# A change to a kernel

A Trainium2 kernel in Tile. Each change is traced through the code before it is run; then its result is given, and at the end why.

## The inputs

From the reference program:

~~~python
D_MODEL = 1024
BATCH = 1
SEQ = 256
DEPTH = 2
HEAD_DIM = 64
MIX_HEADS = 12
MIX_WIDTH = MIX_HEADS * HEAD_DIM
MEM_HEADS = 4
MEM_WIDTH = MEM_HEADS * HEAD_DIM
MEM_LEN = 256
CONV_WIDTH = 3
ROPE_DIM = HEAD_DIM // 4
ROPE_THETA = 500000.0
MOBA_BLOCK = 256
MOBA_TOPK = 3
MOBA_Q_CHUNK = 16
D_FF = 2816
N_EXPERTS = 8
TOP_K = 2
LN_EPS = 1e-5
N_A_LAYERS = DEPTH // 2
N_B_LAYERS = DEPTH - N_A_LAYERS
N_DENSE = (DEPTH + 1) // 2
N_MOE = DEPTH // 2
DEEPNORM_ALPHA = float((2 * DEPTH) ** 0.25)
DEEPNORM_BETA = float((8 * DEPTH) ** -0.25)
ATTN_SCALE = HEAD_DIM ** -0.5
kernel_name = 'hybrid_shortconv_moba_yoco_deepnorm_moe'
_drawn_inputs = setup_inputs
def setup_inputs(seed: int = 0) -> dict:
    key = jax.random.key(seed)
    ks = jax.random.split(key, 20)
    f32 = jnp.float32
    def nrm(k, shape, scale):
        return jax.random.normal(k, shape, f32) * scale
    x = nrm(ks[0], (BATCH, SEQ, D_MODEL), 1.0)
    mem = nrm(ks[1], (BATCH, MEM_LEN, D_MODEL), 1.0)
    offset = jax.random.randint(ks[2], (BATCH, 1), 0, 1024, dtype=jnp.int32)
    positions = offset + jnp.arange(SEQ, dtype=jnp.int32)[None, :]
    w_in_a = nrm(ks[3], (N_A_LAYERS, D_MODEL, 3 * MIX_WIDTH + MEM_WIDTH), D_MODEL ** -0.5)
    conv_a = nrm(ks[4], (N_A_LAYERS, CONV_WIDTH, MIX_WIDTH), CONV_WIDTH ** -0.5)
    w_q_b = nrm(ks[5], (N_B_LAYERS, D_MODEL, MIX_WIDTH + MEM_WIDTH), D_MODEL ** -0.5)
    w_kv_shared = nrm(ks[6], (D_MODEL, 2 * MIX_WIDTH), D_MODEL ** -0.5)
    w_mem_kv = nrm(ks[7], (DEPTH, D_MODEL, 2 * MEM_WIDTH), D_MODEL ** -0.5)
    w_o = nrm(ks[8], (DEPTH, MIX_WIDTH + MEM_WIDTH, D_MODEL), (MIX_WIDTH + MEM_WIDTH) ** -0.5 * DEEPNORM_BETA)
    ln1_g = 1.0 + nrm(ks[9], (DEPTH, D_MODEL), 0.02)
    ln1_b = nrm(ks[10], (DEPTH, D_MODEL), 0.02)
    ln2_g = 1.0 + nrm(ks[11], (DEPTH, D_MODEL), 0.02)
    ln2_b = nrm(ks[12], (DEPTH, D_MODEL), 0.02)
    w_gu_dense = nrm(ks[13], (N_DENSE, D_MODEL, 2 * D_FF), D_MODEL ** -0.5)
    w_down_dense = nrm(ks[14], (N_DENSE, D_FF, D_MODEL), D_FF ** -0.5 * DEEPNORM_BETA)
    w_router = nrm(ks[15], (N_MOE, D_MODEL, N_EXPERTS), D_MODEL ** -0.5)
    w_gu_moe = nrm(ks[16], (N_MOE, N_EXPERTS, D_MODEL, 2 * D_FF), D_MODEL ** -0.5)
    w_down_moe = nrm(ks[17], (N_MOE, N_EXPERTS, D_FF, D_MODEL), D_FF ** -0.5 * DEEPNORM_BETA)
    return {'x': x, 'mem': mem, 'positions': positions, 'w_in_a': w_in_a, 'conv_a': conv_a,
            'w_q_b': w_q_b, 'w_kv_shared': w_kv_shared, 'w_mem_kv': w_mem_kv, 'w_o': w_o,
            'ln1_g': ln1_g, 'ln1_b': ln1_b, 'ln2_g': ln2_g, 'ln2_b': ln2_b,
            'w_gu_dense': w_gu_dense, 'w_down_dense': w_down_dense, 'w_router': w_router,
            'w_gu_moe': w_gu_moe, 'w_down_moe': w_down_moe}
def setup_inputs(seed=0):
    import zlib
    import numpy as np
    out = dict(_drawn_inputs(seed))
    spreads = {}
    factors = {}
    for name, (base, spread) in spreads.items():
        noise = np.random.default_rng([zlib.crc32(name.encode()), seed]).standard_normal(out[name].shape)
        drawn = base * np.exp(spread * noise) if base else spread * noise
        out[name] = jnp.asarray(drawn.astype(out[name].dtype))
    for name, factor in factors.items():
        out[name] = (out[name] * factor).astype(out[name].dtype)
    return out
~~~

## The kernel

This version passes the check below. Parts that the changes do not touch are left out, as marked.

~~~python
from contextlib import ExitStack, contextmanager
import numpy as np
import concourse.bacc as _bacc
import concourse.bass as bass
import concourse.tile as tile
from concourse import mybir
from concourse._compat import with_exitstack
from concourse.bass_utils import run_bass_kernel_spmd
from concourse.masks import make_identity
F32 = mybir.dt.float32
F32R = mybir.dt.float32r
BF16 = mybir.dt.bfloat16
I32 = mybir.dt.int32
AF = mybir.ActivationFunctionType
OP = mybir.AluOpType
AX = mybir.AxisListType
P = 128
D = 1024
KT = 8
S = 256
TB = 2
HD = 64
MIX = 768
MEMW = 256
# ... lines 25 to 30 stand in the diff
SCALE = 0.125
OFF = 1000.0
INV_FREQ = (1.0, 0.1939227432012558, 0.03760603070259094, 0.007292664609849453, 0.0014142135623842478,
            0.00027424818836152554, 5.3182957344688475e-05, 1.0313385246263351e-05)
@with_exitstack
def trunk_kernel(ctx: ExitStack, tc: tile.TileContext, x, mem, positions, w_in_a, conv_a, w_q_b,
# ... lines 37 to 39 left out
    pool = lambda n, **k: tc.tile_pool(name=n, bufs=1, **k)
    const = ctx.enter_context(pool("const"))
    ring = ctx.enter_context(pool("ring"))
# ... lines 43 to 46 left out
    def banks(n=2):
        return [psum.tile([P, 512], F32, name="pa", tag="pa", bufs=4) for _ in range(n)]
    def bank():
        return psum.tile([P, 512], F32, name="pb", tag="pb", bufs=4)
    def mm(o, l, r, start, stop=True):
        nc.tensor.matmul(o, l, r, start=start, stop=stop, skip_group_check=True)
    class Stream:
        def __init__(self):
            self.specs, self.parts, self.raw = [], {}, {}
            self.pools, self.split_pools, self.home = [], [], {}
# ... lines 57 to 62 stand in the diff
            self.pools.append([pool, tag, bufs, 0])
            return self.pools[-1]
        def split_slots(self, pool, tag, bufs):
            self.split_pools.append([pool, tag, bufs, 0, bufs])
            return self.split_pools[-1]
        def retire(self, p):
            p[2] = 0
        def drop(self, p):
            assert p[2] == p[3] == 0
        def load(self, limit=None):
            while self.n_dma < min(len(self.specs), limit or len(self.specs)):
                free = [p for p in self.pools if p[3] < p[2]]
                if not free:
                    return
                p = free[0]
                p[3] += 1
# ... lines 79 to 85 stand in the diff
                else:
                    nc.sync.dma_start(raw[:, :n].rearrange("p (a b) -> p a b", a=dims[0]), src)
# ... lines 88 to 94 stand in the diff
            p[3] += 1
            self.home[self.n_hi] = p
            hi = p[0].tile([P, PC], F32R, name="hi", tag="hi" + p[1], bufs=p[2])
            nc.scalar.copy(hi[:, :n], raw[:, :n])
            self.parts[self.n_hi] = [hi[:, :n].rearrange("p (a b) -> p a b", a=self.specs[self.n_hi][1][0])]
            self.n_hi += 1
        def low(self):
            raw, n, p = self.raw.pop(self.n_lo)
            q = self.home[self.n_lo]
            lo = q[0].tile([P, PC], F32R, name="lo", tag="lo" + q[1], bufs=q[4])
            hi = self.parts[self.n_lo][0]
            v = lo[:, :n].rearrange("p (a b) -> p a b", a=hi.shape[1])
            (nc.gpsimd if self.spare > 0 else nc.vector).tensor_sub(
                v, raw[:, :n].rearrange("p (a b) -> p a b", a=hi.shape[1]), hi)
            self.spare -= 1
            self.parts[self.n_lo].append(v)
            self.n_lo += 1
            p[3] -= 1
            self.load()
        def pump(self):
            while not self.held:
# ... lines 116 to 122 stand in the diff
        def highs(self):
            while self.more():
                self.high()
        def step(self):
            if self.more():
                self.high()
                self.low()
        def lows(self):
            while self.n_lo < self.n_hi:
                self.low()
        def get(self, n=1):
            got = []
            for _ in range(n):
                while self.n_hi <= self.n_got:
                    self.high()
                while self.n_lo <= self.n_got:
                    self.low()
                got.append(self.parts.pop(self.n_got))
                self.n_got += 1
            return got
        def done(self):
# ... lines 144 to 156 stand in the diff
    def rows(w):
        return w.rearrange("(k p) c -> p k c", p=P)
    def split(hi, lo, src):
        nc.scalar.copy(hi, src)
        nc.vector.tensor_sub(lo, src, hi)
    identf = const.tile([P, P], F32, name="identf")
    make_identity(nc, identf)
# ... lines 164 to 167 left out
    xh = act.tile([P, KT, S], F32R, name="xh", tag="xh")
    xl = act.tile([P, KT, S], F32R, name="xl", tag="xl")
    def trans_split(src, hi, lo, tb, halves=(0, 1)):
        for h in halves:
            pt = bank()
            for i in range(4):
                nc.tensor.transpose(pt[:, i * P:(i + 1) * P], src[:, (4 * h + i) * P:(4 * h + i + 1) * P],
                                    identf)
            ptv = pt.rearrange("p (a b) -> p a b", a=4)
            split(hi[:, 4 * h:4 * h + 4, tb * P:(tb + 1) * P], lo[:, 4 * h:4 * h + 4, tb * P:(tb + 1) * P], ptv)
    def last(gen, tasks=(), every=1):
        tasks, v = list(tasks), None
        for i, v in enumerate(gen):
            if i % every == every - 1 and tasks:
                t = tasks.pop(0)
                if t:
                    t()
        for t in tasks:
            if t:
                t()
        return v
    def prod_ws(n, nb, ah, al):
        v = [b.rearrange("p (i t) -> p i t", i=2) for b in banks(nb // 2)]
        kt = 0
        for _ in range(n):
            w_hi, w_lo = st.get()[0]
            for k in range(w_hi.shape[1]):
                for i in range(nb):
                    w_h, w_l = w_hi[:, k, i * P:(i + 1) * P], w_lo[:, k, i * P:(i + 1) * P]
                    mm(v[i // 2][:, i % 2], w_h, ah[:, kt], start=(kt == 0 and i % 2 == 0))
                    mm(v[i // 2][:, i % 2], w_h, al[:, kt], start=False)
                    mm(v[i // 2][:, i % 2], w_l, ah[:, kt], start=False)
                kt += 1
                if k + 1 < w_hi.shape[1]:
# ... lines 202 to 204 left out
    def prod_ts(dst, piece, ah, al, kt0=0, first=True, done=True, late=False, outer=False):
        w_hi, w_lo = piece
        ks = range(w_hi.shape[1])
        terms = [[(k, a, w) for a, w in ((ah, w_hi), (ah, w_lo), (al, w_hi))] for k in ks]
        if late:
            terms = [[(k, ah, w) for w in (w_hi, w_lo)] for k in ks] + [[(k, al, w_hi) for k in ks]]
        dst = list(enumerate(dst))
        for part in [[d] for d in dst] if outer else [dst]:
            start = first
            for i, term in enumerate(terms):
                for k, a, w in term:
                    for j, d in part:
                        mm(d, a(kt0 + k), w[:, k, j * 512:j * 512 + d.shape[-1]], start=start)
                    start = False
                if i + 1 < len(terms):
                    yield
        if done:
            st.done()
        yield
# ... lines 224 to 230 left out
        for _ in range(3):
# ... lines 232 to 245 left out
    def ln_sums(dst, old, add):
        stats = small.tile([P, 2, 6], F32, name="ln_st", tag="ln_st", bufs=2)
        for h in range(2):
            sl = slice(h * 512, (h + 1) * 512)
# ... lines 250 to 264 left out
    def layer_norm(dst, old, add, gb, mid=None):
# ... lines 266 to 273 left out
    class Unit:
# ... lines 275 to 300 left out
        def transp(self):
            self.pt = []
            for h in range(2):
                ps = bank()
                for qb in range(2):
                    for kb in range(2):
                        if self.causal and kb > qb:
                            continue
                        nc.tensor.transpose(ps[:, kb * S + qb * P:kb * S + (qb + 1) * P],
                                            self.p[qb][0][:, h, kb * P:(kb + 1) * P], identf)
                t = self.pool.tile([P, 2, S], F32, name="probT", tag="probT", bufs=4)
                tf = t.rearrange("p k q -> p (k q)")
                e = nc.scalar.copy if h == 0 else nc.vector.tensor_copy
# ... lines 314 to 318 left out
                self.pt.append(t)
        def values(self):
            ps = bank()
            for kb in range(2):
                q0 = kb * P if self.causal else 0
                for h in range(2):
                    mm(ps[h * HD:(h + 1) * HD, q0:S], self.v[kb][:, h * HD:(h + 1) * HD],
                       self.pt[h][:, kb, q0:], start=(kb == 0))
            split(self.oh, self.ol, ps[:, :S])
    def cols(w, c0, n, ks=None):
        out, k = [], 0
        for q in ks or [PC // n] * (KT * n // PC):
            out.append((w[:, k:k + q, c0:c0 + n], (q, n)))
            k += q
        return out
    W_O_ORDER = ((0, 2, 6, 4), (6, 0, 2, 4))
    def wo_specs(l):
        return [(rows(w_o[l])[:, k:k + 2], (2, D)) for k in W_O_ORDER[l]]
# ... lines 337 to 339 left out
    NG = NF // 2
    TAIL = 3
    wm = [rows(w_mem_kv[l]) for l in range(2)]
    st.add(*cols(w_in, MIX, 512, (1, 1, 2, 2, 2)), *cols(w_in, MIX + 512, 512), *cols(w_in, MIX + 1024, 512))
    st.add(*cols(w_in, 3 * MIX, MEMW), *cols(wm[0], 0, MEMW), *cols(wm[0], MEMW, MEMW))
    st.add(*cols(w_in, 0, 512), *cols(w_in, 512, 256), *wo_specs(0), *cols(wm[1], 0, MEMW),
# ... lines 346 to 348 left out
    def down_spec(g):
        return (wd[:, 2 * g:2 * g + 2], (2, D))
    for g in range(NG):
        st.add(*up_specs(g))
        if 0 < g <= NG - TAIL:
            st.add(down_spec(g - 1))
    st.add(*[down_spec(g) for g in range(NG - TAIL, NG)])
# ... lines 356 to 362 stand in the diff
    def expert_up(e, c):
        f0, nf = CH[e][c]
        w, step = nf * P, PC // (2 * nf * P)
        return [(wgu[e][:, k:k + step, :, f0 * P:f0 * P + w], (step, 2, w)) for k in range(0, KT, step)]
    def expert_down(e, c):
        f0, nf = CH[e][c]
# ... lines 369 to 383 stand in the diff
    xt = res.tile([P, TB, D], F32, name="xt", tag="xt", bufs=2)
    for h in range(2):
        for tb in range(TB):
            nc.sync.dma_start(xt[:, tb, h * 512:(h + 1) * 512], x[0, tb * P:(tb + 1) * P, h * 512:(h + 1) * 512])
            if tb == 0:
                st.load(h + 1)
    st.load(4)
    mem_t = res.tile([P, TB, D], F32, name="xt", tag="xt", bufs=2)
    for h in range(2):
        for tb in range(TB):
            trans_split(xt[:, tb], xh, xl, tb, (h,))
            if tb == 0:
                st.high()
                st.lows()
    st.load()
    st.pump()
    mh = act.tile([P, KT, S], F32R, name="mh")
    ml = act.tile([P, KT, S], F32R, name="ml")
# ... lines 402 to 409 left out
    memT_h = conv.tile([P, KT, S], F32R, name="memT_h")
    memT_l = conv.tile([P, KT, S], F32R, name="memT_l")
    cw_in = conv.tile([18, P], F32, name="cw_in")
    nc.gpsimd.dma_start(cw_in, conv_a[0].rearrange("k (b p) -> (k b) p", p=P))
    nc.gpsimd.memset(zT[:, :, 0:2], 0.0)
    nc.gpsimd.memset(km[0:HD, :, 1, :], 0.0)
    nc.gpsimd.memset(km[HD:P, :, 0, :], 0.0)
# ... lines 417 to 424 stand in the diff
    before = const.tile([P, P], F32, name="before")
    nc.gpsimd.affine_select(before, ones, pattern=[[1, P]], compare_op=OP.is_gt, fill=0.0, base=0,
                            channel_multiplier=-1)
    lower = const.tile([P, TB, NE, NE], F32, name="lower")
    nc.gpsimd.memset(lower, 1.0)
    nc.gpsimd.affine_select(lower, lower, pattern=[[0, TB], [1, NE], [-1, NE]], compare_op=OP.is_gt, fill=0.0,
                            base=0, channel_multiplier=0)
    posi = const.tile([P, TB], I32, name="posi")
    nc.gpsimd.dma_start(posi, positions[0].rearrange("(t p) -> p t", p=P))
    def load_mem():
        for tb in range(TB):
            nc.sync.dma_start(mem_t[:, tb], mem[0, tb * P:(tb + 1) * P])
    v = last(prod_ws(5, 4, xh, xl), [None, None, load_mem])
    for h in range(2):
        nc.scalar.copy(cT[:, 2 * h:2 * h + 2], v[h])
    ptc = bank()
    nc.tensor.transpose(ptc[:, :18], cw_in, identf[:18, :18])
    nc.vector.tensor_copy(cw, ptc[:, :18])
    st.retire(raw1)
    v = last(prod_ws(2, 4, xh, xl))
    nc.scalar.copy(cT[:, 4:6], v[0])
    nc.vector.tensor_tensor(zT[:, 0:2, 2:], cT[:, 0:2], v[1], op=OP.mult)
    def conv_taps(i):
        nc.vector.tensor_scalar(yT[:, i], zT[:, i, 2:], cw[:, 12 + i:13 + i], None, op0=OP.mult)
        for k in (1, 0):
            nc.vector.scalar_tensor_tensor(yT[:, i], zT[:, i, k:k + S], cw[:, 6 * k + i:6 * k + i + 1],
                                           yT[:, i], op0=OP.mult, op1=OP.add)
    turns = [lambda tb=tb, h=h: trans_split(mem_t[:, tb], memT_h, memT_l, tb, (h,))
             for h in range(2) for tb in range(TB)]
    v = last(prod_ws(2, 4, xh, xl), turns, every=2)
    for h in range(2):
        nc.vector.tensor_tensor(zT[:, 2 + 2 * h:4 + 2 * h, 2:], cT[:, 2 + 2 * h:4 + 2 * h],
                                v[h], op=OP.mult)
    v = last(prod_ws(1, 2, xh, xl), [lambda: conv_taps(0), None, lambda: conv_taps(1), None, lambda: conv_taps(2)])
    nc.scalar.copy(qm, v[0])
    def mem_keys(tasks=()):
        v = last(prod_ws(1, 2, memT_h, memT_l), tasks)
        nc.scalar.copy(km[0:HD, :, 0, :], v[0][0:HD])
        nc.scalar.copy(km[HD:P, :, 1, :], v[0][HD:P])
    def mem_values(tasks=(), tasks2=()):
        pv = bank()
        pc = st.get()[0]
        for mb in range(2):
            sl = slice(mb * P, (mb + 1) * P)
            last(prod_ts([pv[:, mb * MEMW:(mb + 1) * MEMW]], pc, lambda k: memT_h[:, k, sl],
# ... lines 470 to 481 left out
    def gate_out(v, i0):
        for h in range(len(v)):
            sl = slice(i0 + 2 * h, i0 + 2 * h + 2)
# ... lines 485 to 492 left out
    def wo_prod(l, dst, pc, i, tb, done, **kw):
        k0 = W_O_ORDER[l][i]
        sl = slice(tb * P, (tb + 1) * P)
# ... lines 496 to 501 left out
    dst = [banks(), banks()]
    pcs = []
    for i in range(2):
        pcs += st.get()
        for tb in range(TB):
# ... lines 507 to 509 left out
        wo_prod(0, dst[0], pcs[i], i, 0, False, outer=(i == 3))
    st.lows()
    st.spare = 2
    layer_norm(x1[:, 0], xt[:, 0], dst[0], gb)
    for i in (2, 3):
        wo_prod(0, dst[1], pcs[i], i, 1, True, outer=(i == 3))
# ... lines 516 to 524 left out
    hT = {}
    dn = [[bank(), bank()] for tb in range(TB)]
    def up(g):
        v = last(prod_ws(2, 4, xh, xl))
        sg = ffn.tile([P, 2, S], F32, name="sg", tag="sg", bufs=2)
        hh = ffn.tile([P, 2, S], F32R, name="hh", tag="hh", bufs=TAIL + 1)
        hl = ffn.tile([P, 2, S], F32R, name="hl", tag="hl", bufs=TAIL + 1)
        nc.scalar.activation(sg, v[0], AF.Silu)
        nc.vector.tensor_tensor(sg, sg, v[1], op=OP.mult)
        split(hh, hl, sg)
        hT[g] = (hh, hl)
    def down(g, pc, tb, done, **kw):
        hh, hl = hT[g]
        sl = slice(tb * P, (tb + 1) * P)
        last(prod_ts(dn[tb], pc, lambda k: hh[:, k, sl], lambda k: hl[:, k, sl], first=(g == 0), done=done,
                     **kw))
# ... lines 541 to 567 left out
    for g in range(NG):
# ... lines 569 to 573 left out
        if 0 < g <= NG - TAIL:
            pc = st.get()[0]
            for tb in range(TB):
                down(g - 1, pc, tb, tb == 1)
    pcs = st.get(TAIL)
# ... lines 579 to 582 left out
    st.spare = 2
# ... lines 584 to 603 left out
    nc.gpsimd.affine_select(maskb, maskb, pattern=[[-1, P]], compare_op=OP.is_ge, fill=-1e30, base=0,
                            channel_multiplier=1)
    def token_prod(pt, pcs, tb, done=True, late=False):
        sl = slice(tb * P, (tb + 1) * P)
        for i, pc in enumerate(pcs):
            yield from prod_ts([pt[1][:, :MIX - 512] if i == 2 else pt[0]], pc, lambda k: xh[:, k, sl],
                               lambda k: xl[:, k, sl], kt0=4 * (i % 2), first=(i != 1), done=done and tb == 1,
                               late=(late and i == 0))
# ... lines 612 to 625 left out
    def turn_heads(t, tb, i0, n, keys):
        ps = bank()
# ... lines 628 to 630 left out
        sl = slice(tb * P, (tb + 1) * P)
# ... lines 632 to 639 left out
    pcs = st.get(3)
    for tb in range(TB):
        pt = banks()
        last(token_prod(pt, pcs, tb, late=(tb == 0)), [] if tb else [None] * 9 + [lambda: trans_split(x2[:, 1], xh, xl, 1)])
# ... lines 644 to 649 left out
    pcs = st.get(3)
    pt = banks()
    last(token_prod(pt, pcs, 0), [None, turn_task(kt, 1, 0, 4, True), None, turn_task(kt, 1, 4, 2, True), None,
                                  None, units[0].scores])
    qt[0] = rope(pt, 0)
    pt = banks()
    last(token_prod(pt, pcs, 1), [units[1].scores, None, units[0].transp, None, turn_task(qt, 0, 0, 4, False), None,
                                  turn_task(qt, 0, 4, 2, False), None, units[1].transp, None, units[0].values,
                                  None, units[1].values])
    qt[1] = rope(pt, 1)
    pcs = st.get(3)
    def value_rows(tb, tasks):
        pt = banks()
        last(token_prod(pt, pcs, tb), tasks)
        nc.scalar.copy(vb[:, tb, :512], pt[0])
        nc.vector.tensor_copy(vb[:, tb, 512:], pt[1][:, :MIX - 512])
    u = units[2:]
    st.spare = 8
# ... lines 668 to 671 left out
    dst = [banks(), banks()]
    pcs = st.get(1)
    u[3].scores()
    wo_prod(1, dst[0], pcs[0], 0, 0, False)
# ... lines 676 to 679 left out
    wo_prod(1, dst[1], pcs[0], 0, 1, True)
    pcs += st.get(1)
# ... lines 682 to 684 left out
    wo_prod(1, dst[0], pcs[1], 1, 0, False)
    u[3].values()
    u[4].transp()
    wo_prod(1, dst[1], pcs[1], 1, 1, True)
    pcs += st.get(2)
    u[5].transp()
    u[4].values()
    wo_prod(1, dst[0], pcs[2], 2, 0, False)
# ... lines 693 to 699 stand in the diff
    st.spare = 8
    layer_norm(x3[:, 0], x2[:, 0], dst[0], gb)
    wo_prod(1, dst[1], pcs[2], 2, 1, True)
# ... lines 703 to 727 stand in the diff
    moe = ctx.enter_context(pool("moe"))
# ... lines 729 to 743 stand in the diff
        nc.scalar.copy(xth[:, tb], x3[:, tb])
        (nc.vector if tb else nc.gpsimd).tensor_sub(xtl[:, tb], x3[:, tb], xth[:, tb])
    def select():
        other, own = lg[:, :, None, :].to_broadcast(T4), lg[:, :, :, None].to_broadcast(T4)
        nc.vector.tensor_tensor(g4, other, own, op=OP.is_gt)
        nc.vector.tensor_tensor(e4, other, own, op=OP.is_equal)
        nc.vector.tensor_tensor(e4, e4, lower, op=OP.mult)
        nc.vector.tensor_tensor(g4, g4, e4, op=OP.add)
        nc.vector.tensor_reduce(rank, g4, axis=AX.X, op=OP.add)
        nc.vector.tensor_scalar(sel, rank, 2.0, None, op0=OP.is_lt)
    def number():
        ps = bank()
        mm(ps[:, 0:NE], before, sel[:, 0], start=True)
        mm(ps[:, NE:2 * NE], ones, sel[:, 0], start=False)
# ... lines 758 to 795 stand in the diff
            mm(ps[:, :NE], ones, sel[:, tb], start=(tb == 0))
        nc.vector.tensor_reduce(mx, lg, axis=AX.X, op=OP.max)
        nc.vector.tensor_tensor(pe, lg, mx[:, :, None].to_broadcast(T3), op=OP.subtract)
        nc.scalar.activation(pe, pe, AF.Exp)
        nc.vector.tensor_tensor(pe, pe, sel, op=OP.mult)
        nc.vector.tensor_reduce(mx, pe, axis=AX.X, op=OP.add)
        nc.vector.reciprocal(mx, mx)
        nc.vector.tensor_tensor(gates, pe, mx[:, :, None].to_broadcast(T3), op=OP.mult)
# ... lines 804 to 967 stand in the diff
    z = ln_scale(mv, TB)
    for tb in range(TB):
        for f, sl in ((ln_apply_gpsimd, slice(896, D)), (ln_apply, slice(0, 448)), (ln_apply, slice(448, 896))):
            f(acc[:, tb], sl, mv[:, tb, 0:1], z[:, tb:tb + 1], gb)
            nc.sync.dma_start(out[0, tb * P:(tb + 1) * P, sl], acc[:, tb, sl])
def kernel(**inputs):
    nc = _bacc.Bacc("TRN2", target_bir_lowering=False, num_devices=1)
    arrays, aps = {}, {}
    for name, a in inputs.items():
        a = np.ascontiguousarray(np.asarray(a))
        arrays[f"in_{name}_dram"] = a
        aps[name] = nc.dram_tensor(f"in_{name}_dram", a.shape, mybir.dt.from_np(a.dtype),
                                   kind="ExternalInput").ap()
    shape = tuple(np.shape(inputs["x"]))
    out = nc.dram_tensor("out_0_dram", shape, F32, kind="ExternalOutput").ap()
# ... lines 983 to 986 left out
~~~

## The check

Each version is built for the chip and then run in the instruction-level simulator with its race detector on. The run must end, and the outputs must be finite and agree with the reference within bounds. A version can fail by a data race, a semaphore race, a deadlock, NaN or inf, wrong values, a read of memory that it has not written, or a refusal by the build. The simulator fills memory that was never written with NaN and refuses most reads of bytes that still belong to an earlier tile. Tile gives a tile its slot at its first write; tiles of one tag take their slots in the order in which the code first writes them, while other ready work may be reordered; a deadlock over slots is found when the kernel is built. The race detector takes semaphore waits and drains, with what follows from them, as order. Queue order serves between TensorE's matmuls and transposes, except in the row-tile case below; on another engine it does not order a compute instruction's write after an earlier compute instruction's read, whatever the distance. It also counts as data races, when nothing orders them, two engines on one PSUM bank and 32-partition quadrant, reads included; two matmuls from different row tiles of one tiling mode into one bank and quadrant; and two Pool instructions in which different Q7 cores both read or both write the same 16 partitions, the cores being counted from each operand's start partition. A wait on an engine's compute instruction covers its earlier compute instructions. Most reads of SBUF or PSUM bytes last written under another tensor's name are refused, padding included.

## Change 1, to the kernel above

~~~diff
--- before.py
+++ after.py
@@ -25,6 +25,9 @@
 DFF = 2816
 NF = DFF // P
 NE = 8
+HALF = 64
+CAP = 96
+PARTS = 3
 PC = 2048
 ALPHA = float(4 ** 0.25)
 EPS = 1e-5
@@ -57,6 +60,7 @@
             self.n_dma = self.n_hi = self.n_lo = self.n_got = self.n_done = 0
             self.held = False
             self.spare, self.lag = 0, 1
+            self.n_split = 0
         def add(self, *specs):
             self.specs += specs
         def slots(self, pool, tag, bufs):
@@ -79,7 +83,9 @@
                 src, dims = self.specs[self.n_dma]
                 n = int(np.prod(dims))
                 raw = p[0].tile([P, PC], F32, name="raw", tag=p[1], bufs=p[2])
-                if len(dims) == 3:
+                if len(dims) == 3 and dims[0] == 1:
+                    nc.sync.dma_start(raw[:, :n].rearrange("p (b c) -> p b c", b=dims[1]), src[:, 0])
+                elif len(dims) == 3:
                     v = raw[:, :n].rearrange("p (a b c) -> p a b c", a=dims[0], b=dims[1])
                     for s in range(dims[1]):
                         nc.sync.dma_start(v[:, :, s], src[:, :, s])
@@ -88,7 +94,7 @@
                 self.raw[self.n_dma] = (raw, n, p)
                 self.n_dma += 1
         def more(self):
-            return self.n_hi < self.n_dma and any(p[3] < p[2] for p in self.split_pools)
+            return self.n_hi < min(self.n_dma, self.n_split) and any(p[3] < p[2] for p in self.split_pools)
         def high(self):
             raw, n, _ = self.raw[self.n_hi]
             p = [p for p in self.split_pools if p[3] < p[2]][0]
@@ -116,7 +122,7 @@
                 more = self.more()
                 if more:
                     self.high()
-                if self.n_lo < self.n_hi - (self.lag if self.n_hi < len(self.specs) else 0):
+                if self.n_lo < self.n_hi - (self.lag if self.n_hi < self.n_split else 0):
                     self.low()
                 elif not more:
                     return
@@ -144,13 +150,22 @@
             self.home.pop(self.n_done)[3] -= 1
             self.n_done += 1
             self.pump()
+        def whole(self):
+            assert self.n_got >= self.n_split and self.n_got < self.n_dma
+            raw, n, _ = self.raw[self.n_got]
+            self.n_got += 1
+            return raw[:, :n].rearrange("p (a b) -> p a b", a=self.specs[self.n_got - 1][1][0])
+        def passed(self):
+            self.raw.pop(self.n_done)[2][3] -= 1
+            self.n_done += 1
+            self.load()
         @contextmanager
         def hold(self):
             self.held = True
             yield
             self.held = False
             self.pump()
-    RAW, RAW2, SPLIT = 3, 5, 3
+    RAW, RAW2, MORE, SPLIT = 3, 4, 1, 3
     st = Stream()
     st.split_slots(ring, "", SPLIT)
     st.slots(ring, "raw", RAW)
@@ -356,7 +371,7 @@
     st.add(*cols(w_kv, 0, 512), *cols(w_kv, 512, 256))
     st.add(*cols(w_q, MIX, MEMW), *cols(w_q, 0, 512), *cols(w_q, 512, 256))
     st.add(*cols(w_kv, MIX, 512), *cols(w_kv, MIX + 512, 256), *wo_specs(1))
-    CH = [[(0, 2)] + [(i, 4) for i in range(2, NF, 4)]] + [[(i, min(4, NF - i)) for i in range(0, NF, 4)]] * (NE - 1)
+    CH = [[(0, 2), (2, 8), (10, 8), (18, 4)]] + [[(0, 8), (8, 8), (16, 6)]] * (NE - 1)
     wgu = [w_gu_moe[0, e].rearrange("(k p) (s f) -> p k s f", p=P, s=2) for e in range(NE)]
     wdn = [rows(w_down_moe[0, e]) for e in range(NE)]
     STEPS = [(e, c) for e in range(NE) for c in range(len(CH[e]))]
@@ -369,15 +384,11 @@
         return [(wdn[e][:, f0 + j:f0 + j + 2], (2, D)) for j in range(0, nf, 2)]
     def expert_specs():
         for i, s in enumerate(STEPS):
-            pcs = expert_up(*s)
-            st.add(*pcs[:2])
-            if i == 2:
-                st.add(*expert_down(*STEPS[0]))
-            st.add(*pcs[2:])
-            if i > 1:
+            st.add(*expert_up(*s))
+            if i > 0:
                 st.add(*expert_down(*STEPS[i - 1]))
-        e, c = STEPS[-1]
-        st.add(*[(wdn[e][:, k:k + 1], (1, D)) for k in range(CH[e][c][0], NF)])
+        st.add(*expert_down(*STEPS[-1]))
+    st.n_split = len(st.specs)
     expert_specs()
     more = ExitStack()
     raw1 = st.slots(more.enter_context(pool("more")), "raw1", 2)
@@ -417,8 +428,8 @@
     gb = ln_vectors(act, ln1_g[0], ln1_b[0])
     wr = const.tile([P, KT, NE], F32, name="wr")
     nc.gpsimd.dma_start(wr, rows(w_router[0]))
-    iota = const.tile([P, 2, P], F32, name="iota")
-    nc.gpsimd.iota(iota, pattern=[[P, 2], [1, P]], base=-int(OFF), channel_multiplier=0,
+    iota = const.tile([P, PARTS, CAP], F32, name="iota")
+    nc.gpsimd.iota(iota, pattern=[[CAP, PARTS], [1, CAP]], base=-int(OFF), channel_multiplier=0,
                    allow_small_or_imprecise_dtypes=True)
     ones = const.tile([P, P], F32, name="ones")
     nc.gpsimd.memset(ones, 1.0)
@@ -693,7 +704,7 @@
     u[5].values()
     st_att.close()
     early = ctx.enter_context(pool("early", side="right"))
-    st.slots(early, "raw2", RAW2 - 1)
+    st.slots(early, "raw2", RAW2)
     st.load()
     x3 = res.tile([P, TB, D], F32, name="xt", tag="xt", bufs=2)
     wo_prod(1, dst[0], pcs[3], 3, 0, False, outer=True)
@@ -703,25 +714,21 @@
     wo_prod(1, dst[1], pcs[3], 3, 1, True, outer=True)
     st.lows()
     lg = small.tile([P, TB, NE], F32, name="lg")
-    xf, xd = {}, {}
+    xf = {}
     def turn_rows(tb):
-        xf[tb] = early.tile([P, KT, P], F32, name="xf", tag="y", bufs=2)
-        pts = []
+        xf[tb] = early.tile([P, KT, P], F32, name="xf", tag="y", bufs=3)
         for h in range(2):
-            pts.append(bank())
+            pt = bank()
             for i in range(4):
-                nc.tensor.transpose(pts[h][:, i * P:(i + 1) * P], x3[:, tb, (4 * h + i) * P:(4 * h + i + 1) * P],
+                nc.tensor.transpose(pt[:, i * P:(i + 1) * P], x3[:, tb, (4 * h + i) * P:(4 * h + i + 1) * P],
                                     identf)
-            pts[h] = pts[h].rearrange("p (a b) -> p a b", a=4)
-            split(xd[tb][:, 4 * h:4 * h + 4, 0], xd[tb][:, 4 * h:4 * h + 4, 1], pts[h])
-        nc.scalar.copy(xf[tb][:, :4], pts[0])
-        (nc.vector.tensor_copy if tb else nc.scalar.copy)(xf[tb][:, 4:], pts[1])
+            (nc.vector.tensor_copy if h else nc.scalar.copy)(
+                xf[tb][:, 4 * h:4 * h + 4].rearrange("p a b -> p (a b)"), pt)
     def logits(tb):
         ps = bank()
         for k in range(KT):
             mm(ps[:, :NE], xf[tb][:, k], wr[:, k], start=(k == 0), stop=(k == KT - 1))
         (nc.vector.tensor_copy if tb else nc.scalar.copy)(lg[:, tb], ps[:, :NE])
-    xd[0] = early.tile([P, KT, 2, P], F32R, name="xd", tag="raw4")
     layer_norm(x3[:, 1], x2[:, 1], dst[1], gb, lambda: turn_rows(0))
     st.drop(split4)
     st1.close()
@@ -729,15 +736,16 @@
     xth = moe.tile([P, TB, D], F32R, name="xth")
     xtl = res.tile([P, TB, D], F32R, name="xtl", tag="xt", bufs=2)
     raw3 = st.slots(moe, "raw3", 1)
-    st.slots(moe, "raw5", 2)
+    st.slots(moe, "raw5", MORE)
+    st.slots(ring, "hi", SPLIT)
+    st.slots(ring, "lo", SPLIT)
     st.load()
-    xd[1] = moe.tile([P, KT, 2, P], F32R, name="xg", tag="xg", bufs=3)
     T3 = [P, TB, NE]
     T4 = [P, TB, NE, NE]
     rt = lambda n, s=T3: moe.tile(s, F32, name=n)
     mx = rt("r_mx", [P, TB])
     pe, sel, rank, gates, slot = rt("r_p"), rt("r_sel"), rt("r_rank"), rt("r_gates"), rt("r_slot")
-    g4, e4 = [moe.tile(T4, F32, name=n, tag="sT", bufs=3) for n in ("r_g4", "r_e4")]
+    g4, e4 = [moe.tile(T4, F32, name=n, tag="sT", bufs=5) for n in ("r_g4", "r_e4")]
     cnt = rt("r_cnt", [P, 1])
     cnti = moe.tile([P, 1], I32, name="r_cnti")
     def row_parts(tb):
@@ -758,38 +766,17 @@
         mm(ps[:, NE:2 * NE], before, sel[:, 1], start=False)
         nc.vector.scalar_tensor_tensor(slot, sel, -OFF, ps[:, :2 * NE].rearrange("p (t e) -> p t e", t=TB),
                                        op0=OP.mult, op1=OP.add)
-    pcs = st.get(2)
-    hd = []
-    def first_columns(tb, tasks, late=False):
-        pt = banks(1)
-        for i, pc in enumerate(pcs):
-            last(prod_ts(pt, pc, lambda t: xd[tb][:, t, 0], lambda t: xd[tb][:, t, 1], kt0=4 * i, first=(i == 0),
-                         done=tb == 1, late=late and i == 0), tasks[i])
-        return pt[0]
+    pcs = [st.whole() for _ in range(2)]
+    hd = {}
+    def first_columns(pt, tb, k0, k1):
+        for k in range(k0, k1):
+            mm(pt, xf[tb][:, k], pcs[k // 4][:, k % 4], start=(k == 0))
     def first_hidden(tb, pt):
-        h = moe.tile([P, 512], F32, name="h")
+        h = moe.tile([P, 512], F32, name="h", tag="h", bufs=2)
         nc.scalar.activation(h[:, :256], pt[:, :256], AF.Silu)
         nc.vector.tensor_tensor(h[:, :256], h[:, :256], pt[:, 256:], op=OP.mult)
-        split(hd[0][:, 0, tb], hd[0][:, 1, tb], h[:, :256])
-    def first_step(gathers):
-        pt = first_columns(0, [[], []], True)
-        st.slots(early, "raw4", 1)
-        st.load()
-        logits(0)
-        turn_rows(1)
-        hd.append(early.tile([P, 2, TB, 256], F32R, name="hd", tag="y", bufs=2))
-        first_hidden(0, pt)
-        with st.hold():
-            st.spare = 1
-            pt1 = first_columns(1, [[lambda: [row_parts(1), row_parts(0)]],
-                                    [lambda: logits(1), lambda: [select(), st.step()]]])
-            number()
-            gathers[0]()
-            st.high()
-            for t in gathers[1:]:
-                t()
-            first_hidden(1, pt1)
-            st.low()
+        hd[tb] = moe.tile([P, 2, 256], F32R, name="hd", tag="hd", bufs=2)
+        split(hd[tb][:, 0], hd[tb][:, 1], h[:, :256])
     def router_gates():
         ps = bank()
         for tb in range(TB):
@@ -804,164 +791,186 @@
         nc.vector.tensor_reduce(cnt, ps[:, :NE], axis=AX.X, op=OP.max)
         nc.vector.tensor_copy(cnti, cnt)
     acc = x3
+    BATCHES = ((0, 1), (2, 3, 4), (5, 6, 7))
     def experts(part):
-        xg, oneh, turned, hts = {}, {}, {}, {}
+        xg, oneh, turned, hs, hts, ys = {}, {}, {}, {}, {}, {}
         tasks = []
-        def one_hots(e):
-            so = moe.tile([P, TB, 2, P], F32R, name="so")
+        def one_hots(es):
+            so = moe.tile([P, TB, len(es), CAP], F32R, name="so", tag="so", bufs=2)
+            g = moe.tile([P, KT, len(es), CAP], F32, name="xg", tag="xg", bufs=2)
             for tb in range(TB):
-                for i in range(2):
-                    nc.vector.tensor_scalar(so[:, tb, i], iota[:, part], slot[:, tb, e + i:e + i + 1], None,
+                for i, e in enumerate(es):
+                    nc.vector.tensor_scalar(so[:, tb, i], iota[:, part], slot[:, tb, e:e + 1], None,
                                             op0=OP.is_equal)
-            for i in range(2):
-                oneh[e + i] = (so, i)
-                xg[e + i] = moe.tile([P, KT, 2, P], F32R, name="xg", tag="xg", bufs=3)
-        def gather(e, k):
-            so = oneh[e][0]
+            for i, e in enumerate(es):
+                oneh[e] = so[:, :, i]
+                xg[e] = g[:, :, i]
+            return so, g
+        def gather(so, g, k):
             ps = bank()
+            n = so.shape[2] * CAP
             for j, src in enumerate((xth, xtl)):
                 for tb in range(TB):
-                    mm(ps[:, j * 256:(j + 1) * 256], src[:, tb, k * P:(k + 1) * P],
-                       so[:, tb].rearrange("p e s -> p (e s)"), start=(j == 0 and tb == 0))
-            v = ps.rearrange("p (j e s) -> p j e s", j=2, e=2)
-            nc.scalar.copy(xg[e][:, k], v[:, :, 0])
-            nc.vector.tensor_copy(xg[e + 1][:, k], v[:, :, 1])
+                    mm(ps[:, :n], src[:, tb, k * P:(k + 1) * P], so[:, tb].rearrange("p e s -> p (e s)"),
+                       start=(j == 0 and tb == 0))
+            (nc.vector.tensor_copy if k % 2 else nc.scalar.copy)(g[:, k].rearrange("p e s -> p (e s)"), ps[:, :n])
         def turn_hot(e):
-            so, i = oneh[e]
             ps = bank()
             for tb in range(TB):
-                nc.tensor.transpose(ps[:, tb * P:(tb + 1) * P], so[:, tb, i].bitcast(F32), identf)
-            turned[e] = moe.tile([P, TB, P], F32R, name="sT", tag="sT", bufs=3)
-            nc.scalar.copy(turned[e].rearrange("p t s -> p (t s)"), ps[:, :TB * P])
-        def gather_tasks(e):
-            return ([lambda: one_hots(e)] + [lambda k=k: gather(e, k) for k in range(KT)] +
-                    [lambda: turn_hot(e), lambda: turn_hot(e + 1)])
-        def up(e, c, k0, k1, hold=False):
+                nc.tensor.transpose(ps[:CAP, tb * P:(tb + 1) * P], oneh[e][:, tb].bitcast(F32), identf)
+            turned[e] = moe.tile([P, TB, P], F32R, name="sT", tag="sT", bufs=5)
+            nc.scalar.copy(turned[e][:CAP].rearrange("p t s -> p (t s)"), ps[:CAP, :TB * P])
+        def batch_tasks(es):
+            made = []
+            return ([lambda: made.extend(one_hots(es))] + [lambda k=k: gather(*made, k) for k in range(KT)] +
+                    [lambda e=e: turn_hot(e) for e in es])
+        def up(e, c, before=()):
+            before = list(before)
             f0, nf = CH[e][c]
-            g = xg[e]
-            w = nf * P
-            if k0 == 0:
-                up.pt = banks(nf // 2)
-            step = PC // (2 * w)
-            dst = up.pt
-            st.held = st.held or hold
-            for k in range(k0, k1, step):
-                last(prod_ts(dst, st.get()[0], lambda t: g[:, t, 0], lambda t: g[:, t, 1], kt0=k, first=(k == 0),
-                             done=False))
-                if tasks:
-                    t = tasks.pop(0)
-                    if t:
-                        t()
-                st.done()
-            if k1 == KT:
-                h = moe.tile([P, 512], F32, name="h")
-                nc.scalar.activation(h[:, :w], up.pt[0][:, :w], AF.Silu)
-                nc.vector.tensor_tensor(h[:, :w], h[:, :w], up.pt[-1][:, 512 - w:], op=OP.mult)
-                hts[e, c] = h
-            if hold:
-                st.held = False
-                st.pump()
+            w = nf * 64
+            g, (pg, pu, px) = xg[e], banks(3)
+            k = 0
+            while k < KT:
+                piece = st.whole()
+                for i in range(piece.shape[1]):
+                    quads = [piece[:, i, q * w:(q + 1) * w] for q in range(4)]
+                    for q, r in enumerate(quads):
+                        o = q % 2 * 64
+                        mm((pu if q > 1 else pg)[o:o + 64, :w], g[:, k, :HALF], r, start=(k == 0))
+                    for q, r in enumerate(quads):
+                        mm(px[32 * q:32 * q + 32, :w], g[:, k, HALF:], r, start=(k == 0))
+                    k += 1
+                st.passed()
+                for queue in (before, tasks):
+                    if queue:
+                        queue.pop(0)()
+                        break
+            h = moe.tile([P, 512], F32, name="h", tag="h", bufs=2)
+            hx = moe.tile([P, 512], F32, name="hx", tag="hx", bufs=2)
+            nc.scalar.activation(h[:, :w], pg[:, :w], AF.Silu)
+            nc.vector.tensor_tensor(h[:, :w], h[:, :w], pu[:, :w], op=OP.mult)
+            nc.scalar.activation(hx[64:, :w], px[:64, :w], AF.Silu)
+            nc.vector.tensor_tensor(hx[64:, :w], hx[64:, :w], px[64:, :w], op=OP.mult)
+            hs[e, c] = (h, hx)
         def turn(e, c):
-            f0, nf = CH[e][c]
-            h = hts[e, c]
+            n = CH[e][c][1] // 2
+            h, hx = hs.pop((e, c))
+            t = moe.tile([P, 8, CAP], F32, name="hT", tag="hT", bufs=2)
+            hts[e, c] = t
             ps = bank()
-            for i in range(nf):
-                nc.tensor.transpose(ps[:, i * P:(i + 1) * P], h[:, i * P:(i + 1) * P], identf)
-            if (e, c) == STEPS[-1]:
-                spare = moe.tile([P, KT, 2, P], F32R, name="xg", tag="xg", bufs=3)
-                hh, hl = spare[:, :, 0], spare[:, :, 1]
-            else:
-                hh = moe.tile([P, 4, P], F32R, name="hh")
-                hl = moe.tile([P, 4, P], F32R, name="hl")
-            split(hh[:, :nf], hl[:, :nf], ps[:, :nf * P].rearrange("p (i t) -> p i t", i=nf))
-            hts[e, c] = (hh, hl)
-        def down(e, c, after=()):
-            f0, nf = CH[e][c]
-            hh, hl = hts[e, c]
+            for j in range(n):
+                nc.tensor.transpose(ps[:, j * P:(j + 1) * P], h[:, j * P:(j + 1) * P], identf)
+            px = bank()
+            for j in range(n):
+                nc.tensor.transpose(px[:, j * 64:(j + 1) * 64], hx[64:, j * P:(j + 1) * P], identf[64:, 64:])
+            nc.scalar.copy(t[:, :2 * n, :HALF].rearrange("p (b j) t -> p j b t", b=2),
+                           ps[:, :n * P].rearrange("p (j b t) -> p j b t", j=n, b=2))
+            nc.vector.tensor_copy(t[:, :2 * n, HALF:].rearrange("p (b j) t -> p j b t", b=2),
+                                  px[:, :n * 64].rearrange("p (j b t) -> p j b t", j=n, b=2))
+        def down(e, c):
+            nf = CH[e][c][1]
+            t = hts.pop((e, c))
             if c == 0:
-                down.y = [bank(), bank()]
+                down.y = bank(), bank()
+            y, yx = down.y
             j = 0
             while j < nf:
-                pc = st.get()[0]
-                last(prod_ts(down.y, pc, lambda t: hh[:, t], lambda t: hl[:, t], kt0=j, first=(c == 0 and j == 0),
-                             outer=(e == NE - 1 and f0 + j == NF - 1)))
-                if j == 0:
-                    for t in after:
-                        t()
-                j += pc[0].shape[1]
-        def rows_split(y):
-            yh = early.tile([P, D], F32R, name="yh", tag="y", bufs=2)
-            yl = early.tile([P, D], F32R, name="yl", tag="y", bufs=2)
-            for h in range(2):
-                sl = slice(h * 512, (h + 1) * 512)
-                split(yh[:, sl], yl[:, sl], y[h])
-            return yh, yl
-        def scatter(e, yh, yl, tb, h):
+                piece = st.whole()
+                for i in range(piece.shape[1]):
+                    start = c == j == 0
+                    for q in range(2):
+                        mm(y[64 * q:64 * q + 64], t[:, j, :HALF], piece[:, i, 512 * q:512 * q + 512], start=start)
+                    for q in range(4):
+                        mm(yx[32 * q:32 * q + 32, :256], t[:, j, HALF:], piece[:, i, 256 * q:256 * q + 256],
+                           start=start)
+                    j += 1
+                st.passed()
+        def rows_split(e):
+            y, yx = down.y
+            ya, yh, yl = [early.tile([P, D], d, name=n, tag="y", bufs=3)
+                          for n, d in (("ya", F32), ("yh", F32R), ("yl", F32R))]
+            for q in range(2):
+                nc.scalar.copy(ya[:HALF, 512 * q:512 * q + 512], y[64 * q:64 * q + 64])
+            for q in range(4):
+                nc.vector.tensor_copy(ya[HALF:CAP, 256 * q:256 * q + 256], yx[32 * q:32 * q + 32, :256])
+            split(yh[:CAP], yl[:CAP], ya[:CAP])
+            ys[e] = yh, yl
+        def scatter(e, tb, h):
             sl = slice(h * 512, (h + 1) * 512)
             ps = bank()
-            mm(ps, turned[e][:, tb], yh[:, sl], start=True)
-            mm(ps, turned[e][:, tb], yl[:, sl], start=False)
+            for i in range(2):
+                mm(ps, turned[e][:CAP, tb], ys[e][i][:CAP, sl], start=(i == 0))
             nc.vector.scalar_tensor_tensor(acc[:, tb, sl], ps, gates[:, tb, e:e + 1], acc[:, tb, sl],
                                            op0=OP.mult, op1=OP.add)
         def scatter_tasks(e):
-            y = rows_split(down.y)
-            return [lambda tb=tb, h=h: scatter(e, *y, tb, h) for h in range(2) for tb in range(TB)]
-        st.spare, st.lag = 0, 0
+            return [lambda tb=tb, h=h: scatter(e, tb, h) for h in range(2) for tb in range(TB)]
         def first_gather():
             ps = bank()
-            for tb in range(TB):
-                for j in range(2):
-                    mm(ps[:, :256], oneh[0][0][:, tb, 0], hd[0][:, j, tb], start=(tb == j == 0))
-            hts[0, 0] = moe.tile([P, 4, P], F32R, name="hl").bitcast(F32).rearrange("p a b -> p (a b)")
-            nc.scalar.copy(hts[0, 0][:, :256], ps[:, :256])
+            for i in range(2):
+                for tb in range(TB):
+                    for j in range(2):
+                        mm(ps[:, i * CAP:(i + 1) * CAP], hd[tb][:, j, i * P:(i + 1) * P], oneh[0][:, tb],
+                           start=(i == tb == j == 0))
+            hts[0, 0] = moe.tile([P, 8, CAP], F32, name="hT", tag="hT", bufs=2)
+            nc.scalar.copy(hts[0, 0][:, :2].rearrange("p a b -> p (a b)"), ps[:, :2 * CAP])
+        def first_step(gathers):
+            pt = banks(2)
+            first_columns(pt[0], 0, 0, KT)
+            logits(0)
+            turn_rows(1)
+            first_hidden(0, pt[0])
+            logits(1)
+            select()
+            row_parts(1)
+            row_parts(0)
+            first_columns(pt[1], 1, 0, 6)
+            number()
+            first_columns(pt[1], 1, 6, KT)
+            for _ in range(2):
+                st.passed()
+            for t in gathers[:1 + KT]:
+                t()
+            first_hidden(1, pt[1])
         def first_acc():
             router_gates()
             for tb in range(TB):
                 nc.vector.tensor_scalar(acc[:, tb], x3[:, tb], ALPHA, None, op0=OP.mult)
-        t = gather_tasks(0)
+        t = batch_tasks(BATCHES[0])
         if part == 0:
-            first_step(t[:4])
-            tasks += [lambda: [t[4](), t[5]()], lambda: [t[6](), t[7]()], lambda: [t[8](), first_gather()],
-                      lambda: [t[9](), t[10](), turn(*STEPS[0])], None, first_acc]
+            first_step(t)
+            tasks += [first_gather] + t[1 + KT:] + [first_acc]
         else:
             for f in t:
                 f()
         for i, (e, c) in enumerate(STEPS):
-            st.lag = int(i > 2)
             if (e, c) == (NE - 1, 2):
                 st.retire(raw3)
-            if e % 2 == 1 and e + 1 < NE and c == 1:
-                tasks += gather_tasks(e + 1)
+            for b in BATCHES[1:]:
+                if e == b[0] - 1 and c == 0:
+                    tasks += batch_tasks(b)
             if part == 0 and i == 0:
                 continue
-            end = (e, c) == STEPS[-1]
-            st.held = end
-            up(e, c, 0, 4)
-            if i == 2:
-                down(*STEPS[0])
-            if i > 1 or i == part == 1:
-                turn(*STEPS[i - 1])
-            if end:
-                st.held = False
-                st.pump()
-            up(e, c, 4, 8, end)
-            if i > 1:
+            up(e, c, [lambda: turn(*STEPS[i - 1])] if i > (part == 0) else [])
+            if i > 0:
                 pe_, pc_ = STEPS[i - 1]
-                down(pe_, pc_, [lambda: turn(e, c)] if end else [])
+                down(pe_, pc_)
                 if pc_ == len(CH[pe_]) - 1:
-                    tasks += [None] + scatter_tasks(pe_)
+                    rows_split(pe_)
+                    tasks += scatter_tasks(pe_)
+        turn(*STEPS[-1])
         down(*STEPS[-1])
+        rows_split(STEPS[-1][0])
         for t in tasks + scatter_tasks(STEPS[-1][0]):
             t()
     experts(0)
     st.drop(raw3)
     gb = ln_vectors(moe, ln2_g[1], ln2_b[1], tag="raw3")
     n_max = nc.values_load(cnti[0:1, 0:1], min_val=0, max_val=S)
-    with tc.If(n_max > P):
-        expert_specs()
-        st.load()
-        st.pump()
-        experts(1)
+    for part in range(1, PARTS):
+        with tc.If(n_max > CAP * part):
+            expert_specs()
+            st.load()
+            experts(part)
     mv = small.tile([P, TB, 2], F32, name="ln_mv2")
     for tb in range(TB):
         nc.vector.bn_aggr(mv[:, tb], ln_sums(acc[:, tb], None, None))
~~~

### Trace

1. Hunks in order.
   - Constants HALF, CAP and PARTS are added.
   - `Stream` gains `n_split`; `load` gains a `dims[0] == 1` branch; `more` and `pump` are limited to `n_split`.
   - `whole`/`passed` hand out raw F32 pieces. RAW2 becomes 4 and MORE 1.
   - `CH` chunks become 8 wide, and `expert_specs` is reordered.
   - `iota` becomes [P,3,96].
   - `early` holds raw2×4 and y×3; raw4 and `xd` go.
   - `moe` holds raw5×1 and sT×5. Ring tags hi and lo become raw slots.
   - `first_step` moves. The expert path is rewritten in F32 with column tiles: xg×2, so×2, h×2, hx×2, hT×2, hd×2.
   - Two `tc.If` parts follow.

2. Stream indices. `st.n_split = len(st.specs)` stands before `expert_specs()` and before any load. At `pcs = [st.whole() ...]` every split piece has been through `get` and `done`, the last by `wo_prod(1, dst[1], pcs[3], 3, 1, True...)`, so n_got = n_done = n_split. `low` pops only split raws, and `passed` pops key n_done. The keys agree.

3. Is piece order equal to use order? Specs are up0 (2 pieces), up1 (8), down0 (1), up2 (8), down1 (4). The code runs `first_step` (2), `up(0,1)`, `down(STEPS[0])`, and so on, with a final `down(STEPS[-1])`. Expert 7's last chunk is 8 up pieces and 3 down pieces. These match in the first, middle and last trips.

4. Do the hi/lo raw slots collide with live split tiles? All split homes are done, and tags "hi" and "lo" have bufs 3 = SPLIT with the same [P,PC] 4-byte size. DMAs into them come after all split tiles in tag order, and Tile makes each wait for the old tile's readers, which depend on nothing later. Raw slots then free in consumption order, so no slot cycle appears. raw3 retires at (7,2); its last piece is passed before `st.drop(raw3)`.

5. Shapes in `up`. For nf=8, step = 2048/2048 = 1, the piece is [P,1,2048] and w=512. For nf=6, n=1536, quads are 384 wide. For nf=4, step 2 gives quads of 256; for nf=2, step 4 gives quads of 128. Quads 0–1 are gate halves and 2–3 up halves. `pg[o:o+64]` and `pu` get 64 tokens per half; `px[32q:...]` gets 32 tokens per quad. Each output has its own quadrants, so `start=(k == 0)` clears only those quadrants of the bank. Output starts 0/32/64/96 are legal column tiles, and all use the full 128 rows, so no row-tile clash arises.

6. The activations shift partitions: `hx[64:, :w]` from `px[:64]`, multiplied by `px[64:]`. The multiply's only SBUF input is `hx[64:]`, with one PSUM input. ScalarE and VectorE touch px in different quadrants and are ordered by the data. Starts are quadrant aligned; the Trainium skill does not forbid differing input and output partitions.

7. `turn`. Transposing h block j gives columns b*64+t, and the feature block is b*n+j; the `"p (b j) t -> p j b t"` view places it so. For hx the operands are `hx[64:]` and `identf[64:,64:]`, both starting at row 64, K=64, output [128,64]: a valid identity block. Does this mix row tiles in one bank? `px` holds only this row tile, `ps` is another bank, and recycled banks pass through an engine read that Tile waits on. hx is read over n*128 = w columns, all written.

8. `down`. `start = c == j == 0` is true once per output quadrant group for each expert. y holds D halves on 64 partitions, yx D quarters on 32. The banks stay live across chunks: two pb banks held, and `turn` takes the other two, released by copies that wait on its transposes. `banks(3)` of four pa buffers waits only for the previous activations.

9. `rows_split` writes ya rows 0–63 from y and 64–95 from yx; only `[:CAP]` is read. turned is written and read on `[:CAP]`. Scatter contracts 96 rows from partition 0 in all operands. No unwritten row is read.

10. Task counts. Part 0, i=1 has no `before`, so its 8 pieces run `first_gather`, two `turn_hot` and `first_acc`; `hts[0,0]` exists before `down`. At e=1 twelve tasks join; `up(1,0)` takes 7 after the turn, 4 scatters of expert 0 join 5 left, `up(1,1)` takes 7 and `up(1,2)` the last 2. xg[2] is therefore ready. At e=4 the same count holds. Scatters of e finish before `rows_split(e+1)`, so the three y slots serve. The first yh and yl take slots of xf, whose last readers are `logits` and `first_columns`.

11. sT order: g4, e4, 0, 1, 2, 3, 4, 5, 6, 7 over five slots. turned[5] replaces turned[0], scattered long before. xg's third batch replaces batch 0, finished at expert 1.

12. `first_step`: xf[tb] F32 against pieces [P,4,512] gives gate 256 and up 256. `first_gather` uses hd hi and lo against one-hots, with one start for the bank; i=1 finds cleared bits and overwrites. Its [P,2,96] result matches `down`. acc aliasing x3 is scaled in `first_acc`, after `row_parts` and `turn_rows`.

13. Slots. Selected tokens get position−1000, iota spans −1000 to −713, and unselected values are non-negative. Three parts cover 288 ≥ 256 tokens, guarded by `n_max > CAP * part`. In later parts i=0 has no turn, and i=1 turns (0,0) with n=1.

14. Space. The absolute total cannot be formed. `moe` before: xg 24576, raw5 16384, sT 3072, so 2048, h 2048, hh and hl 4096 = 52224. After: 18432, 8192, 5120, 4608, h 4096, hx 4096, hT 6144, hd 4096 = 54784. That is +2560; `early` loses 4096 and const gains 128, so the net is smaller.

15. Dtypes: F32 pairs with F32 in `up`, `down` and `turn`; F32R pairs with F32R in gather and scatter. F32 sums replace the split products, which keeps precision.

16. Weighing: no fault has been followed to a failure. The riskiest new access is the row-64 transpose into px beside 128-row transposes; `px = bank()` gives it its own bank. Remaining doubt lies in left-out pool lines and builder rules on tiled F32 operands. Forecast: the version should pass.

Verdict before the run: it passes the check (chance of passing: 77 in 100).

### Result

The version passed the check. It also gave the right result on a Trainium2 chip.

## Why change 1 passed

A near version was refused by the build:

~~~text
AssertionError: In a pool, same tags must have the same bufs, align_bytes and offset, but bufs 5 != 3 or align_bytes 32 != 32 or offset None != None for sT
  line 953, in experts: up(e, c, [lambda: turn(*STEPS[i - 1])] if i > 1 or part else [])
  line 846, in up: queue.pop(0)()
  line 826, in <lambda>: [lambda e=e: turn_hot(e) for e in es])
  line 821, in turn_hot: turned[e] = moe.tile([P, TB, P], F32R, name="sT", tag="sT", bufs=5)
~~~

From that version to this one:

~~~diff
--- before.py
+++ after.py
@@ -746,5 +746,5 @@
     mx = rt("r_mx", [P, TB])
     pe, sel, rank, gates, slot = rt("r_p"), rt("r_sel"), rt("r_rank"), rt("r_gates"), rt("r_slot")
-    g4, e4 = [moe.tile(T4, F32, name=n, tag="sT", bufs=3) for n in ("r_g4", "r_e4")]
+    g4, e4 = [moe.tile(T4, F32, name=n, tag="sT", bufs=5) for n in ("r_g4", "r_e4")]
     cnt = rt("r_cnt", [P, 1])
     cnti = moe.tile([P, 1], I32, name="r_cnti")
@@ -951,5 +951,5 @@
             if part == 0 and i == 0:
                 continue
-            up(e, c, [lambda: turn(*STEPS[i - 1])] if i > 1 or part else [])
+            up(e, c, [lambda: turn(*STEPS[i - 1])] if i > (part == 0) else [])
             if i > 0:
                 pe_, pc_ = STEPS[i - 1]
~~~

The place where it could most easily have broken is the `sT` tag, which is written at two sites. `g4, e4 = [moe.tile(T4, F32, name=n, tag="sT", bufs=5) ...]` declares it first. `turned[e] = moe.tile([P, TB, P], F32R, name="sT", tag="sT", bufs=5)` in `turn_hot` takes it again. The message states the rule: in one pool, same tags must have the same bufs. The near version left `bufs=3` on `g4, e4`, so it was refused with "bufs 5 != 3 ... for sT", reached from `turn_hot` through `up`. In this version both sites say 5.

The other differing line is the task list given to `up`. `i > (part == 0)` means i > 1 in part 0 and i > 0 in later parts. The near `i > 1 or part` would also queue a turn at i = 0 of part 1, where `STEPS[i - 1]` is `STEPS[-1]`. Each call of `experts` makes `hs` anew, so it is empty there and `hs.pop((e, c))` would likely raise KeyError (not run: the build stopped earlier, in an `up` call).

Five slots hold the order g4, e4, then `turned` 0 to 7: `turned[5]` takes the slot of `turned[0]`, which was scattered during expert 1.

The trace in hindsight. One clause of step 8 is too narrow: `banks(3)` waits not only for the previous activations but also for a VectorE multiply, since `pu` and `px` are read by the `tensor_tensor` lines; those wait on nothing later, so the step's conclusion stands. Step 11 lays both `sT` sites over five slots but does not set the two `bufs` arguments side by side, which is what the near version's build refused. Step 13, "i=0 has no turn", covers the second differing line. The recounts hold: 52224 and 54784 bytes, 12 batch tasks at expert 1 of which `up(1,0)` takes 7, and iota from -1000 to -713. The pass in simulator and on the chip settles the doubts of steps 7 and 16 about the row-64 transpose and the tiled F32 operands for this run, and the space total that step 14 could not form. Step 2 rested partly on left-out lines.

To carry over. When a change raises the slot count of a pool tag at one `tile()` site, check that every other site of that tag in the pool states the same `bufs`; when a loop runs again for later parts, check what `STEPS[i - 1]` names at i = 0.
